# A change to a kernel

A Trainium2 kernel in raw Bass. Each change is traced through the code before it is run; then its result is given, and at the end why.

## The inputs

From the reference program:

~~~python
D_MODEL = 1024
BATCH = 1
SEQ = 128
DEPTH = 4
DEC_BATCH = 1
DEC_SEQ = 512
PAST_LEN = 128
GRID_W = 64
N_MIXERS = 3
N_HEADS = 16
N_KV_HEADS = 4
HEAD_DIM = D_MODEL // N_HEADS
Q_PER_KV = N_HEADS // N_KV_HEADS
QKV_DIM = (N_HEADS + 2 * N_KV_HEADS) * HEAD_DIM
WINDOW = 128
BLOCK = 128
ROPE_THETA = 10000.0
POOL_WINDOWS = (2, 4, 8, 16)
N_POOL_GROUPS = 4
POOL_GROUP_DIM = D_MODEL // N_POOL_GROUPS
N_FFT_GROUPS = 4
FFT_GROUP_DIM = D_MODEL // N_FFT_GROUPS
D_FF = ((8 * D_MODEL // 3 + 127) // 128) * 128
CONV_W = 3
EPS = 1e-6
NEG_INF = -1e30
N_ATTN_LAYERS = (DEPTH + 2) // 3
N_POOL_LAYERS = (DEPTH + 1) // 3
N_FFT_LAYERS = DEPTH // 3
kernel_name = 'hybrid_diffusion_prefix_trunk_step'
_drawn_inputs = setup_inputs
def setup_inputs(seed: int = 0) -> dict:
    key = jax.random.key(seed)
    ks = jax.random.split(key, 24)
    def nrm(k, shape, scale=1.0):
        return jax.random.normal(k, shape, jnp.float32) * scale
    cache_shape = (DEC_BATCH, N_ATTN_LAYERS, PAST_LEN, N_KV_HEADS, HEAD_DIM)
    return {
        'x_prompt': nrm(ks[0], (BATCH, SEQ, D_MODEL)),
        'x_sample': nrm(ks[1], (DEC_BATCH, DEC_SEQ, D_MODEL)),
        'cache_k': nrm(ks[2], cache_shape),
        'cache_v': nrm(ks[3], cache_shape),
        'c': nrm(ks[4], (DEC_BATCH, D_MODEL)),
        'c_ctx': nrm(ks[5], (D_MODEL,)),
        'norm_mix': 1.0 + nrm(ks[6], (DEPTH, D_MODEL), 0.1),
        'norm_ffn': 1.0 + nrm(ks[7], (DEPTH, D_MODEL), 0.1),
        'ada_w': nrm(ks[8], (DEPTH, D_MODEL, 6 * D_MODEL), 0.5 * D_MODEL ** -0.5),
        'ada_b': nrm(ks[9], (DEPTH, 6 * D_MODEL), 0.02),
        'attn_w_qkv': nrm(ks[10], (N_ATTN_LAYERS, D_MODEL, QKV_DIM), D_MODEL ** -0.5),
        'attn_q_norm': 1.0 + nrm(ks[11], (N_ATTN_LAYERS, HEAD_DIM), 0.1),
        'attn_k_norm': 1.0 + nrm(ks[12], (N_ATTN_LAYERS, HEAD_DIM), 0.1),
        'attn_sink': nrm(ks[13], (N_ATTN_LAYERS, N_HEADS)),
        'attn_w_o': nrm(ks[14], (N_ATTN_LAYERS, N_HEADS * HEAD_DIM, D_MODEL), (N_HEADS * HEAD_DIM) ** -0.5),
        'pool_w': nrm(ks[15], (N_POOL_LAYERS, N_POOL_GROUPS, POOL_GROUP_DIM, POOL_GROUP_DIM), POOL_GROUP_DIM ** -0.5),
        'pool_scale': 1.0 + nrm(ks[16], (N_POOL_LAYERS, D_MODEL), 0.1),
        'fnet_w': nrm(ks[17], (N_FFT_LAYERS, D_MODEL, D_MODEL), D_MODEL ** -0.5),
        'ffn_w_in': nrm(ks[18], (DEPTH, D_MODEL, 2 * D_FF), D_MODEL ** -0.5),
        'ffn_conv_w': nrm(ks[19], (DEPTH, CONV_W, 2 * D_FF), CONV_W ** -0.5),
        'ffn_conv_b': nrm(ks[20], (DEPTH, 2 * D_FF), 0.02),
        'ffn_w_out': nrm(ks[21], (DEPTH, D_FF, D_MODEL), D_FF ** -0.5),
    }
def setup_inputs(seed=0):
    import zlib
    import numpy as np
    out = dict(_drawn_inputs(seed))
    spreads = {}
    factors = {'cache_k': 3.174, 'attn_q_norm': 8.0, 'attn_sink': 8.0, 'ffn_conv_b': 5.079}
    for name, (base, spread) in spreads.items():
        noise = np.random.default_rng([zlib.crc32(name.encode()), seed]).standard_normal(out[name].shape)
        drawn = base * np.exp(spread * noise) if base else spread * noise
        out[name] = __import__('jax').numpy.asarray(drawn.astype(out[name].dtype))
    for name, factor in factors.items():
        out[name] = (out[name] * factor).astype(out[name].dtype)
    return out
~~~

## The kernel

This version passes the check below. Parts that the changes do not touch are left out, as marked.

~~~python
from contextlib import ExitStack
import numpy as np
import concourse.bass as bass
from concourse import mybir
F32 = mybir.dt.float32
F32R = mybir.dt.float32r
ALU = mybir.AluOpType
ACT = mybir.ActivationFunctionType
P = 128
D = 1024
KT = D // P
LAT, CTX = 512, 128
LAT0, CTX0 = 1, 514
NT = 644
NH = NT // 2
DEPTH = 4
KINDS = ("attn", "pool", "fnet", "attn")
HD = 64
# ... lines 19 to 21 left out
HALF = FT // 2
AW = 256
NCH = 6 * D // AW
CT = AW // P
# ... lines 26 to 29 left out
POOL_SPAN = [(max(P * b - REACH, 0), min(P * (b + 1) + REACH, LAT)) for b in range(LAT // P)]
POOL_AT = (0, P + REACH, P + REACH, 2 * P + 3 * REACH, 3 * P + 4 * REACH)
POOL_COLS = 4 * P + 4 * REACH
MIX_UNITS = {"attn": 20, "pool": 0, "fnet": 8}
FFN_UNITS = 2 * (2 * HALF + KT)
# ... lines 35 to 40 stand in the diff
RMS0 = [sum(2 + (10 if k == "attn" else 0) for k in KINDS[:i]) for i in range(DEPTH)]
STREAMS = ((LAT0, LAT, 0), (CTX0, CTX, 1))
class Chain:
    def __init__(self, eng, sem):
        self.eng, self.sem, self.n, self.off = eng, sem, 0, 0
# ... lines 46 to 54 left out
def build(nc, t):
    with ExitStack() as ctx:
        def sb(name, shape, dt=F32, stack=None):
            return (stack or ctx).enter_context(nc.sbuf_tensor(name, shape, dt))
        def sem(name):
            return ctx.enter_context(nc.semaphore(name))
        x = sb("x", [P, KT, NT])
        h_hi = sb("h_hi", [P, KT, NT], F32R)
        h_lo = sb("h_lo", [P, KT, NT], F32R)
        w_raw = [sb(f"w_raw{s}", [P, HALF, P]) for s in range(2)]
        w_hi = [sb(f"w_hi{s}", [P, HALF, P], F32R) for s in range(2)]
# ... lines 66 to 71 stand in the diff
        gains = sb("gains", [P, DEPTH, 2, KT, 2])
        gain_now = sb("gain_now", [P, KT, 2])
        pool_scale = sb("pool_scale", [P, KT, 2])
        pool_gate = sb("pool_gate", [P, KT, 2])
        conv = sb("conv", [P, DEPTH * 2 * FT, 4])
# ... lines 77 to 80 left out
        ones = sb("ones", [P, 1])
        two_heads = sb("two_heads", [P, 2])
        ident = sb("ident", [P, P])
# ... lines 84 to 89 stand in the diff
        with ExitStack() as a:
            sq = [sb(f"sq{s}", [P, NT], F32, a) for s in range(2)]
            sq_sum = sb("sq_sum", [P, NT], F32, a)
# ... lines 93 to 139 left out
        ps = ctx.enter_context(nc.psum_tensor("ps", [P, 8, 512], F32))
        INV_LAT, INV_CTX = 4, 5
        SUMS = slice(256, 266)
        ADA_APART = ps[:, 6, 0:AW], ps[:, 7, 0:CT * ROW_COLS]
# ... lines 144 to 169 left out
        hh_made = sem("hh_made")
        hl_made = sem("hl_made")
        cond_made = sem("cond_made")
# ... lines 173 to 179 stand in the diff
        conv_done = sem("conv_done")
        silu_made = sem("silu_made")
        prod_made = sem("prod_made")
# ... lines 183 to 222 left out
        def explicit(layer, second):
            return KINDS[layer] in ("pool", "fnet") and not second
        def halves(ap):
# ... lines 226 to 231 stand in the diff
        for layer, kind in enumerate(KINDS):
            if kind == "attn":
                a = layer // 3
                units += [(KT, t["w_qkv"], 12 * a + n) for n in range(12)]
                units += [(KT, t["w_o"], KT * a + n) for n in range(KT)]
            elif kind == "fnet":
                units += [(KT, t["w_fnet"], n) for n in range(KT)]
            for half in range(2):
                units += [(KT, t["w_in"], (2 * layer + half) * 2 * HALF + n) for n in range(2 * HALF)]
                units += [(HALF, t["w_out"], (2 * layer + half) * KT + n) for n in range(KT)]
        assert len(units) == UNIT0[DEPTH]
        COND_CONSTS = ((cond_act, "cond"), (pick, "pick"))
        CONSTS = ((ada_bias, "ada_bias"), (gains, "gains"), (pool_scale, "pool_scale"),
# ... lines 245 to 251 left out
        KEYS = ((128, 384), (0, 384), (0, 384), (0, 256), (128, 256))
        BLOCKS = ((1, 2, 3), (0, 1, 2, 3), (0, 1, 2, 3), (0, 1, 3), (1,))
        WORK = [(nb, tile) for nb in range(5) for tile in range(KT)]
        def chunk_of_work(layer, w):
            c = FIRST_CHUNKS + w // 2 - 1
            return c if layer == 0 and w % 2 == 0 and FIRST_CHUNKS <= c < NCH else None
        def out_bank(layer, w):
            return ps[:, 6 + (w % 2 if layer else 0), 0:P]
        block = ctx.enter_context(nc.Block())
        @block.sync
        def _(sp):
            def load_unit(u, par, k, src):
                if not isinstance(u, int) or u >= 2:
                    sp.wait_ge(lo_made, u - 1)
                sp.dma_start(w_raw[par][:, 0:k, :], src).then_inc(raw_in[par], 16)
            def load_units(u0, n):
                for u in range(u0, u0 + n):
                    k, arr, row = units[u]
# ... lines 270 to 277 stand in the diff
                return arr[bass.ds(row, 1)].rearrange("a p (k c) -> p (a k) c", k=k)
            def load_first(c):
                sp.dma_start(first_w[c - 2][:], chunk_rows(c)).then_inc(first_in[c - 2], 16)
            for dst, src in COND_CONSTS:
                sp.dma_start(dst[:], t[src]).then_inc(cond_in, 16)
            sp.dma_start(x[:], t["x"]).then_inc(x_in, 16)
            for c in range(2):
                load_chunk(c, c, chunk_rows(c))
            for c in range(2, 4):
                load_first(c)
            for dst, src in CONSTS:
                sp.dma_start(dst[:], t[src]).then_inc(const_in, 16)
            for c in range(4, 6):
                load_first(c)
# ... lines 292 to 298 stand in the diff
                    load_units(u0, 2)
                    sp.wait_ge(unit_done, u0)
                a = layer // 3
                if kind == "attn":
                    for dst, src in ((rope_cos[:], t["rope_cos"]), (rope_sin[:], t["rope_sin"]),
                                     (band[:], t["band"]), (ck[:], t["cache_k"][a]), (cv[:], t["cache_v"][a])):
                        sp.dma_start(dst, src).then_inc(stage_in, 16)
                elif kind == "fnet":
                    sp.dma_start(tab_raw[:, 0:6, :], t["dft"][4:10].rearrange("k p c -> p k c")).then_inc(tab_in[1], 16)
                    sp.dma_start(ctx_tab[:], t["dft_ctx"]).then_inc(ctx_tab_in, 16)
                for n in range(MIX_UNITS[kind]):
                    if n >= 2:
                        load_units(u0 + n, 1)
                    if layer == 0 and n in (2, 3):
                        load_chunk(FIRST_CHUNKS + n - 2, n % 2, chunk_rows(FIRST_CHUNKS + n - 2))
                    if kind == "attn" and n == 13:
                        sp.wait_ge(qk_ready, 10 * (a + 1))
                        sp.wait_ge(qkv_out, 12 * (a + 1))
                        sp.dma_start(t["new_k"][a], qkv[:, K0:K0 + 2, CTX0:CTX0 + CTX]).then_inc(out_sent, 16)
                        sp.dma_start(t["new_v"][a], qkv[:, V0:V0 + 2, CTX0:CTX0 + CTX]).then_inc(out_sent, 16)
                        if layer == 0:
                            for c in range(FIRST_CHUNKS + 2, NCH):
                                load_chunk(c, c % 2, chunk_rows(c))
                if layer + 1 < DEPTH and KINDS[layer + 1] == "pool":
                    sp.wait_ge(o_done, 40 * (a + 1))
                    sp.dma_start(pool_tab[:], t["pool_tab"]).then_inc(pool_in, 16)
                for half in range(2):
                    ub = u0 + MIX_UNITS[kind] + half * (2 * HALF + KT)
                    up_row = (2 * layer + half) * 2 * HALF
                    if half and layer + 1 < DEPTH and KINDS[layer + 1] == "fnet":
# ... lines 329 to 353 stand in the diff
                sp.dma_start(t["y"][:, o, :], x[:, o, :]).then_inc(out_sent, 16)
            sp.wait_ge(out_sent, 16 * (4 + KT))
        @block.gpsimd
        def _(pool):
# ... lines 358 to 368 left out
            for layer in range(DEPTH):
                for second in (False, True):
                    m = 2 * layer + second
                    for kk in range(1, KT):
# ... lines 373 to 375 left out
                        pool.tensor_tensor(sq_sum[:], sq_sum[:], sq[kk % 2][:], ALU.add).then_inc(sq_added, 1)
                    if KINDS[layer] == "attn" and not second:
# ... lines 378 to 381 left out
                        for w in range(w0, w0 + 40):
                            nb, tile = WORK[w - w0]
                            end = KEYS[nb][1] if nb == 4 else 512
# ... lines 385 to 392 left out
        def _(pe):
            def unit(u, par, k, rhs, ready=None, prior=None, middle=None):
                pe.wait_ge(lo_made, u + 1)
                if prior is None or not isinstance(prior, int) or prior > 0:
                    pe.wait_ge(taken[par], prior)
                for kk in range(k):
                    if middle and kk == k // 2:
                        middle()
                    if ready:
                        ready(kk)
                    b_hi, b_lo = rhs(kk)
                    for n, (w, b) in enumerate(((w_hi, b_hi), (w_hi, b_lo), (w_lo, b_hi))):
                        for hf in range(2):
                            mm = pe.matmul(ps[:, 2 * par + hf, 0:NH], w[par][:, kk, :],
                                           b[:, hf * NH:(hf + 1) * NH],
                                           start=(kk == 0 and n == 0), stop=(kk == k - 1 and n == 2))
                mm.then_inc(unit_done, 1)
            def h_tiles(kk):
# ... lines 411 to 413 left out
            def unit_pair(u, layer, second):
                def tile(s, kk):
# ... lines 416 to 420 left out
                    for n, (w, b) in enumerate(((w_hi, h_hi), (w_hi, h_lo), (w_lo, h_hi))):
                        for hf in range(2):
                            mm = pe.matmul(ps[:, 2 * s + hf, 0:NH], w[s][:, kk, :],
                                           b[:, kk, hf * NH:(hf + 1) * NH],
                                           start=(kk == 0 and n == 0), stop=(kk == KT - 1 and n == 2))
                    if kk == KT - 1:
                        mm.then_inc(unit_done, 1)
# ... lines 428 to 437 left out
            def block_sums(src, sel, cols):
                for tb in range(5):
                    at = TOKEN_BLOCKS[tb]
                    c0 = SUMS.start + 2 * tb
                    mm = pe.matmul(ps[:, INV_CTX, c0:c0 + cols], src[:, at:at + P], sel, start=True, stop=True)
                return mm
            def turn_back(r):
                pe.wait_ge(inv_made, r + 1)
                for tb in range(5):
                    out = ps[:, INV_LAT, tb * P:(tb + 1) * P] if tb < 4 else ps[:, INV_CTX, 0:P]
                    mm = pe.transpose(out, inv_wide[:, tb, :], ident[:])
                mm.then_inc(inv_turned, 1)
# ... lines 450 to 466 left out
            def chunk_turn(c):
                return c // 2 if c < 2 else c // 2 - (FIRST_CHUNKS - 2) // 2
            def ada_multiply(batch, b, par, turn, out=ADA_APART):
                if batch == 0 and b >= 2:
                    weights = first_w[b - 2]
                    pe.wait_ge(first_in[b - 2], 16)
                else:
                    weights = ada_w[par]
                    pe.wait_ge(ada_in[par], turn * 16 + 16)
                first = isinstance(b, int) and b == 0
                if first and batch:
                    pe.wait_ge(ada_row, batch)
                    pe.wait_ge(ada_done, batch)
                for r in range(2):
                    for j in range(4):
                        mm = pe.matmul(out[0][32 * j:32 * j + 32, :],
# ... lines 483 to 489 stand in the diff
                    mm = pe.matmul(out[1][:, n * ROW_COLS:(n + 1) * ROW_COLS], ada_rows[:, n * P:(n + 1) * P],
                                   pick[:], start=True, stop=True)
                mm.then_inc(ada_col, 1)
# ... lines 493 to 495 left out
            for c in range(FIRST_CHUNKS):
                ada_multiply(0, c, c % 2, chunk_turn(c))
            ada_turn(0)
            pe.wait_ge(const_in, 16 * len(CONSTS))
            for layer, kind in enumerate(KINDS):
# ... lines 501 to 504 left out
                if kind == "attn":
# ... lines 506 to 513 left out
                    for v in range(2):
                        if v or a:
                            pe.wait_ge(v_ready, 2 * a + v)
                        for tb in range(5):
                            at = TOKEN_BLOCKS[tb]
                            mm = pe.transpose(ps[:, 6 + tb // 4, (tb % 4) * P:(tb % 4 + 1) * P],
                                              qkv[:, V0 + v, at:at + P], ident[:])
                        mm.then_inc(v_turned, 1)
# ... lines 522 to 526 left out
                    def scores(w):
# ... lines 528 to 532 left out
                        for hd in range(2):
# ... lines 534 to 538 left out
                            mm = pe.matmul(out[:, lo:hi], q, qkv[rows, K0 + ga, first:first + hi - lo],
                                           start=True, stop=True)
                            if nb < 4:
                                mm = pe.matmul(out[:, 384:512], q, ck[rows, ga, :], start=True, stop=True)
                            mm.then_inc(s_done, 1)
                    def turn(w):
                        nb, _ = WORK[w - w0]
                        for hd in range(2):
# ... lines 547 to 551 left out
                            for b in BLOCKS[nb]:
                                mm = pe.transpose(ps[:, 4 + hd, b * P:(b + 1) * P],
                                                  prob[w % 3][:, hd, b * P:(b + 1) * P], ident[:])
                            mm.then_inc(t_done, 1)
                    def values(w):
# ... lines 557 to 561 left out
                        for b in BLOCKS[nb]:
                            for hd in range(2):
                                kv = slice(HD * (2 * ga + hd), HD * (2 * ga + hd + 1))
                                v = cv[:, kv] if b == 3 else v_tok[:, nb - 1 + b, kv]
                                mm = pe.matmul(out_bank(layer, w)[HD * hd:HD * hd + HD, :], v,
                                               probT[w % 2][hd][:, b * P:(b + 1) * P],
                                               start=(b == BLOCKS[nb][0]), stop=(b == BLOCKS[nb][-1]))
                        mm.then_inc(o_done, 1)
# ... lines 570 to 585 left out
                elif kind == "pool":
                    def group_product(n):
                        par, g = n % 2, n // 2
# ... lines 589 to 593 left out
                        for tb in range(5):
                            at = TOKEN_BLOCKS[tb]
                            for kk in range(2):
                                mm = pe.matmul(ps[:, 4 + 2 * par + tb // 4, (tb % 4) * P:(tb % 4 + 1) * P],
                                               h_whole[:, 2 * g + kk, at:at + P], ada_w[0][:, n, kk * P:(kk + 1) * P],
                                               start=(kk == 0), stop=(kk == 1))
                        mm.then_inc(z_done, 1)
                    def pooling(n):
                        par, g = n % 2, n // 2
# ... lines 603 to 608 left out
                        for tb in range(5):
                            t0, t1 = POOL_SPAN[tb] if tb < 4 else (0, CTX)
                            mm = pe.matmul(ps[:, 2 * par + tb // 4, t0:t1], z[par][:, tb * P:(tb + 1) * P],
                                           pool_tab[:, g, POOL_AT[tb]:POOL_AT[tb] + t1 - t0],
                                           start=(tb in (0, 4)), stop=(tb in (3, 4)), skip_group_check=True)
                        mm.then_inc(pool_done, 1)
# ... lines 615 to 619 left out
                else:
                    pe.wait_ge(tabl_made, 2)
                    for g in range(4):
                        for tb in range(5):
# ... lines 624 to 634 left out
                            for kk in range(2):
                                for n, (hx, tab) in enumerate(((h_hi, tab_hi), (h_hi, tab_lo), (h_lo, tab_hi))):
                                    mm = pe.matmul(ps[:, 4 + tb % 4, :], hx[:, 2 * g + kk, at:at + P],
                                                   tab[:, kk, :], start=(kk == 0 and n == 0),
                                                   stop=(kk == 1 and n == 2))
                            mm.then_inc(ft_mm, 1)
# ... lines 641 to 644 left out
                        for c in range(2):
                            if g:
                                pe.wait_ge(ftl_made, 6 * (g - 1) + 4 + c + 1)
                            for tb in range(4):
                                for part in range(2):
                                    col = part * 256 + c * P
                                    for n, (ab, tab) in enumerate(((ab_hi, tab_hi), (ab_hi, tab_lo),
                                                                   (ab_lo, tab_hi))):
                                        pe.matmul(ps[:, 2 * c, :], ab[:, tb, col:col + P],
# ... lines 654 to 656 left out
                            for part in range(2):
                                col = part * 256 + c * P
                                mm = pe.matmul(ps[:, 2 * c + 1, 0:CTX], ab_ctx[:, col:col + P],
                                               ctx_tab[:, part * P:part * P + P], start=(part == 0),
                                               stop=(part == 1))
                            mm.then_inc(ft_mm, 1)
# ... lines 663 to 699 stand in the diff
                            u = i * 2 + (ub + 2 * HALF + 2 + n)
                            unit(u, n, HALF, f_tiles, None, i + (ub + 2 * HALF + 2) // 2)
        @block.scalar
        def _(act):
            def split_hi(u, par, k, turn):
                if not isinstance(u, int) or u >= 2:
                    act.wait_ge(unit_done, u - 1)
                act.wait_ge(raw_in[par], turn * 16 + 16)
                act.activation(w_hi[par][:, 0:k, :], w_raw[par][:, 0:k, :], ACT.Copy).then_inc(hi_made, 1)
# ... lines 709 to 734 left out
            def root(i, done, used, scale, cols):
# ... lines 736 to 738 left out
                act.activation(rms[:, :, 0:cols],
                               ps[:, INV_CTX, SUMS].rearrange("p (b c) -> p b c", c=2)[:, :, 0:cols], ACT.Sqrt,
                               bias=eps[:, 0:1], scale=scale).then_inc(rms_made, 1)
            def gained(layer, second, tiles):
                m = 2 * layer + second
                shift = 24 if second else 0
                for kk in tiles:
# ... lines 746 to 748 left out
                    for at, n, cnd in STREAMS:
                        op = act.activation(h_hi[:, kk, at:at + n], x[:, kk, at:at + n], ACT.Identity,
                                            scale=gain_now[:, kk, cnd:cnd + 1])
# ... lines 752 to 772 left out
            act.activation(cond_act[:], cond_act[:], ACT.Silu).then_inc(cond_made, 1)
# ... lines 774 to 778 left out
            for layer, kind in enumerate(KINDS):
                u0 = UNIT0[layer]
                norm(layer, False, 1 if layer and not explicit(layer, False) else 0)
                if kind == "attn":
# ... lines 783 to 803 left out
                    def exps(w):
# ... lines 805 to 808 left out
                        for hd in range(2):
                            st = stat[:, w % 2, hd, :]
                            act.wait_ge(max_made, 2 * w + hd + 1)
                            act.activation(prob[w % 3][:, hd, lo:hi + 1], prob[w % 3][:, hd, lo:hi + 1], ACT.Exp,
                                           bias=st[:, 1:2], scale=HD ** -0.5,
                                           accum_out=st[:, 2:3]).then_inc(exp_made, 1)
# ... lines 815 to 848 left out
                if kind == "fnet":
# ... lines 850 to 852 left out
                    for g in range(4):
                        for tb in range(5):
                            act.wait_ge(ft_mm, 7 * g + tb + 1)
                            act.activation(ab_hi[:, tb, :] if tb < 4 else ab_ctx[:], ps[:, 4 + tb % 4, :],
                                           ACT.Copy).then_inc(fth_made, 1)
                        for c in range(2):
                            act.wait_ge(ft_mm, 7 * g + 5 + c + 1)
                            act.activation(h_hi[:, 2 * g + c, LAT0:LAT0 + LAT], ps[:, 2 * c, :], ACT.Copy)
                            act.activation(h_hi[:, 2 * g + c, CTX0:CTX0 + CTX], ps[:, 2 * c + 1, 0:CTX],
# ... lines 862 to 864 left out
                if kind != "pool":
                    for n in range(KT):
                        if n == KT - 1:
                            act.wait_ge(unit_done, u0 + MIX_UNITS[kind])
                            gained(layer, True, (0,))
# ... lines 870 to 875 stand in the diff
                    act.wait_ge(taken[par], half_u + 1)
                    act.wait_ge(conv_done, v + 1)
                    act.wait_ge(prod_made, pair + 1)
                    for at, n, cnd in STREAMS:
                        op = act.activation(u_pad[par][:, at + 1:at + 1 + n], scaled[par][:, at:at + n],
                                            ACT.Identity, bias=scaled[par][:, SH0 + cnd:SH0 + cnd + 1])
                    op.then_inc(u_padded, 1)
                    act.wait_ge(u_padded, v + 1)
                    act.wait_ge(cond_made, 1)
                    act.activation(conv_out[par][:], u_pad[par][:, 1:NT + 1], ACT.Identity,
                                   bias=conv[:, v, 3:4] if isint else conv[:, bass.ds(v, 1), 3],
                                   scale=conv[:, v, 1:2] if isint else conv[:, bass.ds(v, 1), 1]
                                   ).then_inc(conv_init, 1)
                    if par == 0:
                        act.wait_ge(conv_done, v + 3)
                        act.activation(gate_act[:], conv_out[0][:], ACT.Silu).then_inc(silu_made, 1)
                for half in range(2):
                    ub = u0 + MIX_UNITS[kind] + half * (2 * HALF + KT)
                    v0 = (2 * layer + half) * 2 * HALF
# ... lines 895 to 923 left out
                if layer + 1 < DEPTH and KINDS[layer + 1] == "fnet":
# ... lines 925 to 927 left out
        def _(dve):
            own = Chain(dve, dve_own)
            def split_lo(u, par, k):
                dve.wait_ge(hi_made, u + 1)
                dve.tensor_tensor(w_lo[par][:, 0:k, :], w_raw[par][:, 0:k, :], w_hi[par][:, 0:k, :].bitcast(F32),
                                  ALU.subtract).then_inc(lo_made, 1)
            def split_next(u):
# ... lines 935 to 944 stand in the diff
                tiles = slice(CT * c0, CT * (c0 + n_chunks))
                dve.tensor_tensor(mods[layer % 2][:, tiles, :].rearrange("p (b n) c -> p b n c", n=CT), cols,
                                  ada_bias[:, layer, tiles, :].rearrange("p (b n) c -> p b n c", n=CT),
                                  ALU.add).then_inc(ada_done, 1)
            def invert(r, cols):
# ... lines 950 to 954 left out
                dve.tensor_copy(inv_wide[:].rearrange("p b (c n) -> p b c n", c=cols),
                                inv_rms[:, :, 0:cols].unsqueeze(3).broadcast_to((P, 5, cols, P // cols))
                                ).then_inc(inv_made, 1)
# ... lines 958 to 964 stand in the diff
                dve.wait_ge(gain_made, m + 1)
                if KINDS[layer] == "pool" and not second:
                    own.link(dve.tensor_tensor(pool_gate[:], md[:, 16:16 + KT, :], pool_scale[:], ALU.mult))
            def gained_low(layer, second, tiles):
                m = 2 * layer + second
                shift = 24 if second else 0
                for kk in tiles:
                    dve.wait_ge(hh_made, KT * m + kk + 1)
                    if kk == 0:
                        dve.tensor_tensor(h_lo[:, :, SH0:NT], mods[layer % 2][:, shift:shift + KT, :],
                                          h_hi[:, :, SH0:NT].bitcast(F32), ALU.subtract)
                    for at, n, cnd in STREAMS:
# ... lines 977 to 981 left out
            def norm(layer, second, first=0):
# ... lines 983 to 993 left out
                dve.tensor_copy(rstd[:, CTX0:CTX0 + CTX], ps[:, INV_CTX, 0:CTX]).then_inc(rstd_made, 1)
# ... lines 995 to 1018 left out
            def rescale(u, par):
                dve.wait_ge(unit_done, u + 1)
                dve.tensor_tensor(halves(scaled[par][:]), product(par), halves(rstd[:]),
                                  ALU.mult).then_inc(taken[par], 1)
            def update(u, par, o, gate):
# ... lines 1024 to 1033 left out
                op.then_inc(taken[par], 1)
            dve.wait_ge(const_in, 16 * len(CONSTS))
            own.link(dve.tensor_scalar(neg_sink[:], sink[:], -1.0, None, ALU.mult))
            dve.tensor_scalar(sink_col[:], sink[:], HD ** 0.5, None, ALU.mult).then_inc(sink_scaled, 1)
# ... lines 1038 to 1041 left out
            for layer, kind in enumerate(KINDS):
# ... lines 1043 to 1057 left out
                if kind == "attn":
# ... lines 1059 to 1061 left out
                    def rotate(i):
# ... lines 1063 to 1076 left out
                        dve.tensor_tensor(lat, lat, swapped[:], ALU.add).then_inc(qk_ready, 1)
# ... lines 1078 to 1087 left out
                    for v in range(2):
# ... lines 1089 to 1091 left out
                        dve.tensor_copy(v_tok[:, 4, v * P:(v + 1) * P], ps[:, 7, 0:P]).then_inc(v_ready, 1)
                    rotate(9)
                    w0 = 40 * a
                    def masked(w):
# ... lines 1096 to 1101 left out
                        for hd in range(2):
                            dve.wait_ge(s_done, 2 * w + hd + 1)
                            st = stat[:, w % 2, hd, :]
                            own.link(dve.tensor_tensor_reduce(
                                out=prob[w % 3][:, hd, lo:hi], in0=ps[:, 2 * (w % 2) + hd, lo:hi],
                                in1=band[:, lo:hi], scale=1.0, scalar=-3e38, op0=ALU.add, op1=ALU.max,
                                accum_out=st[:, 0:1]))
                            head = 8 * ga + 4 * hd + r
                            dve.tensor_scalar(st[:, 1:2], st[:, 0:1], -(HD ** -0.5), neg_sink[:, a, head:head + 1],
                                              ALU.mult, ALU.min).then_inc(max_made, 1)
                    def normed(w):
# ... lines 1113 to 1118 left out
                        for hd in range(2):
                            dve.tensor_scalar(prob[w % 3][:, hd, lo:hi], prob[w % 3][:, hd, lo:hi],
                                              st[:, hd, 5:6], None, ALU.mult).then_inc(p_ready, 1)
# ... lines 1122 to 1138 left out
                    if layer == 0:
                        dve.wait_ge(ada_done, 2)
# ... lines 1141 to 1147 left out
                else:
# ... lines 1149 to 1170 left out
                    else:
                        for g in range(4):
                            if g < 2:
                                normed_tiles(layer, (2 * g + 4, 2 * g + 5))
                            for n in (2 * g, 2 * g + 1):
                                dve.wait_ge(pool_done, n + 1)
                                for at, m, cnd in STREAMS:
                                    op = dve.scalar_tensor_tensor(x[:, n, at:at + m], ps[:, 2 * (n % 2) + cnd, 0:m],
                                                                  gate[:, n, cnd:cnd + 1], x[:, n, at:at + m],
                                                                  ALU.mult, ALU.add)
                                op.then_inc(pool_taken, 1)
                norm(layer, True, 0 if kind == "pool" else 1)
                gate = mods[layer % 2][:, 40:40 + KT, :]
# ... lines 1184 to 1190 stand in the diff
                    split_lo(u + 2, par, k_next)
                    dve.wait_ge(conv_init, v + 1)
                    own.link(dve.scalar_tensor_tensor(conv_out[par][:], u_pad[par][:, 0:NT], cw(0),
                                                      conv_out[par][:], ALU.mult, ALU.add))
                    dve.scalar_tensor_tensor(conv_out[par][:], u_pad[par][:, 2:NT + 2], cw(2), conv_out[par][:],
                                             ALU.mult, ALU.add).then_inc(conv_done, 1)
                    if par == 1:
                        dve.wait_ge(silu_made, pair + 1)
                        dve.wait_ge(conv_done, v + 3)
                        dve.wait_ge(fl_made, pair + 1)
                        dve.tensor_tensor(prod[:], gate_act[:], conv_out[1][:], ALU.mult).then_inc(prod_made, 1)
                        dve.wait_ge(prod_made, pair + 2)
                        if isint:
                            fh, fl = f_hi[:, tile, :], f_lo[:, tile, :]
                        else:
# ... lines 1206 to 1235 stand in the diff
                            gain(layer + 1, False)
                        update(ud + n, n % 2, n, gate)
# ... lines 1238 to 1243 stand in the diff
    tok = np.arange(LAT)
    d = p % HD
    pos = np.where((d // 32 == 0)[:, None], (tok // 64)[None], (tok % 64)[None]).astype(f)
# ... lines 1247 to 1254 left out
    for g, w in enumerate(WINDOWS):
        for n, blocks in ((LAT, (0, 1, 3)), (CTX, (4,))):
            src, dst = np.arange(n)[:, None], np.arange(n)[None]
            first, end = np.clip(dst - w // 2, 0, n), np.clip(dst + w - w // 2, 0, n)
            mean = np.where((src >= first) & (src < end), (1.0 / (end - first)).astype(f), f(0)) - (src == dst)
            for b in blocks:
                t0, t1 = POOL_SPAN[b] if b < 4 else (0, CTX)
# ... lines 1262 to 1282 left out
def lay_out(i):
# ... lines 1284 to 1300 left out
    cond[:, :, ROW_COLS - 2] = i["c"][0].reshape(KT, P).T
    cond[:, :, ROW_COLS - 1] = i["c_ctx"].reshape(KT, P).T
    heads = [8 * (tl // 4) + 4 * hd + tl % 4 for tl in range(KT) for hd in range(2)]
    qcols = np.concatenate([np.arange(HD * h, HD * h + HD) for h in heads])
    cols = np.concatenate([np.arange(D + 256, D + 512), np.arange(D, D + 256), qcols])
    pairs = [n for j in range(FT) for n in (j, FT + j)]
    w_in = unit_rows(i["ffn_w_in"], KT).reshape(DEPTH, 2 * FT, P, KT * P)[:, pairs].reshape(-1, P, KT * P)
    conv = np.concatenate([i["ffn_conv_w"], i["ffn_conv_b"][:, None]], 1)
    conv = column(conv)[:, :, :, pairs].transpose(0, 1, 3, 2).reshape(P, DEPTH * 2 * FT, 4)
    head_gain = np.stack([np.tile(i["attn_q_norm"], (1, 2)), np.tile(i["attn_k_norm"], (1, 2))], -1)
    ck = i["cache_k"][0].reshape(2, P, 2, P).transpose(0, 3, 2, 1)
# ... lines 1312 to 1318 stand in the diff
        "w_qkv": unit_rows(i["attn_w_qkv"][:, :, cols], KT),
        "w_o": unit_rows(i["attn_w_o"][:, qcols], KT),
        "w_pool": unit_rows(i["pool_w"][0], 2).transpose(1, 0, 2).reshape(P, KT, 2 * P),
        "w_fnet": unit_rows(i["fnet_w"], KT),
        "w_in": w_in,
        "w_out": unit_rows(i["ffn_w_out"].reshape(DEPTH, 2, HALF * P, D), HALF),
        "conv": conv,
        "head_gain": head_gain.transpose(1, 0, 2),
        "sink": np.broadcast_to(i["attn_sink"], (P, 2, NHEADS)),
        "cache_k": ck,
        "cache_v": i["cache_v"][0].reshape(2, P, 256),
# ... lines 1330 to 1347 left out
~~~

## The check

Each version is built for the chip and then run in the instruction-level simulator with its race detector on. The run must end, and the outputs must be finite and agree with the reference within bounds. A version can fail by a data race, a semaphore race, a deadlock, NaN or inf, wrong values, a read of memory that it has not written, or a refusal by the build. The simulator fills memory that was never written with NaN and refuses most reads of bytes that still belong to an earlier tile. The race detector takes semaphore waits and drains, with what follows from them, as order. Queue order serves between TensorE's matmuls and transposes, except in the row-tile case below; on another engine it does not order a compute instruction's write after an earlier compute instruction's read, whatever the distance. It also counts as data races, when nothing orders them, two engines on one PSUM bank and 32-partition quadrant, reads included; two matmuls from different row tiles of one tiling mode into one bank and quadrant; and two Pool instructions in which different Q7 cores both read or both write the same 16 partitions, the cores being counted from each operand's start partition. A wait on an engine's compute instruction covers its earlier compute instructions. Most reads of SBUF or PSUM bytes last written under another tensor's name are refused, padding included.

## Change 1, to the kernel above

~~~diff
--- before.py
+++ after.py
@@ -35,6 +35,7 @@
 FIRST_CHUNKS = 2 * D // AW
 COND_COLS = 62
 ROW_COLS = 32
+TURNS0 = (NCH - FIRST_CHUNKS + 2) // 2
 SH0 = NT - 2
 UNIT0 = [sum(MIX_UNITS[k] + FFN_UNITS for k in KINDS[:i]) for i in range(DEPTH + 1)]
 SQ0 = [sum(2 * KT + (10 if k == "attn" else 0) for k in KINDS[:i]) for i in range(DEPTH)]
@@ -66,6 +67,7 @@
         w_lo = [sb(f"w_lo{s}", [P, HALF, P], F32R) for s in range(2)]
         ada_w = [sb(f"ada_w{s}", [P, KT, AW]) for s in range(2)]
         ada_rows = sb("ada_rows", [P, AW])
+        cond_wide = sb("cond_wide", [P, 2, D])
         cond_act = sb("cond_act", [P, KT, COND_COLS])
         mods = [sb(f"mods{s}", [P, 48, 2]) for s in range(2)]
         ada_bias = sb("ada_bias", [P, DEPTH, 48, 2])
@@ -84,6 +86,7 @@
         pick = sb("pick", [P, ROW_COLS])
         eps = sb("eps", [P, 1])
         u_pad = [sb(f"u_pad{s}", [P, NT + 2]) for s in range(2)]
+        dots = sb("dots", [P, 2, 2])
         rstd = sb("rstd", [P, NT])
         rms = sb("rms", [P, 5, 2])
         inv_rms = sb("inv_rms", [P, 5, 2])
@@ -173,7 +176,9 @@
         ada_in = [sem(f"ada_in{s}") for s in range(2)]
         first_in = [sem(f"first_in{c}") for c in range(2, FIRST_CHUNKS)]
         cond_in = sem("cond_in")
-        ada_mm = sem("ada_mm")
+        wide_in = sem("wide_in")
+        wide_made = sem("wide_made")
+        ada_used = sem("ada_used")
         ada_row = sem("ada_row")
         ada_col = sem("ada_col")
         ada_done = sem("ada_done")
@@ -226,6 +231,8 @@
             return ap.rearrange("p (a b) -> p a b", a=2)
         def z_product(s):
             return ps[:].rearrange("p b n -> p (b n)")[:, (4 + 2 * s) * 512:(4 + 2 * s) * 512 + 5 * P]
+        def row_tile(s):
+            return ada_w[s][:].rearrange("p k c -> p (k c)")[:, 0:D]
         def product(s):
             return ps[:, 2 * s:2 * s + 2, 0:NH]
         units = []
@@ -270,8 +277,13 @@
                     load_unit(u, u % 2, k, arr[row].rearrange("p (k c) -> p k c", k=k))
             def load_chunk(c, par, src):
                 if not isinstance(c, int) or c >= 2:
-                    sp.wait_ge(ada_mm, c - 1)
+                    sp.wait_ge(ada_used, c - 1)
                 sp.dma_start(ada_w[par][:], src).then_inc(ada_in[par], 16)
+            def load_tile(n, par):
+                sp.wait_ge(ada_used, n + (NCH - 1))
+                row = t["ada_t"][n] if isinstance(n, int) else \
+                    t["ada_t"][bass.ds(n, 1)].rearrange("a p k -> p (a k)")
+                sp.dma_start(row_tile(par), row).then_inc(ada_in[par], 16)
             def chunk_rows(c):
                 return t["ada_w"][c].rearrange("p (k c) -> p k c", k=KT)
             def looped(arr, k, row):
@@ -292,7 +304,8 @@
             load_units(0, 2)
             for c in range(6, FIRST_CHUNKS):
                 load_first(c)
-            sp.wait_ge(ada_mm, FIRST_CHUNKS)
+            sp.dma_start(cond_wide[:], t["cond_wide"]).then_inc(wide_in, 16)
+            sp.wait_ge(ada_used, FIRST_CHUNKS)
             for layer, kind in enumerate(KINDS):
                 u0 = UNIT0[layer]
                 if layer and kind != "pool":
@@ -329,25 +342,30 @@
                         sp.wait_ge(pool_done, KT)
                         sp.dma_start(tab_raw[:, 6:10, :],
                                      t["dft"][0:4].rearrange("k p c -> p k c")).then_inc(tab_in[0], 16)
-                    c0 = NCH * (layer + 1) + half * NCH // 2
+                    t0 = 48 * layer + 24 * half
+                    more = layer + 1 < DEPTH
                     with sp.Fori(0, HALF // 2) as i:
                         for n in range(4):
                             load_unit(i * 4 + (ub + n), n % 2, KT, looped(t["w_in"], KT, i * 4 + (up_row + n)))
-                            if n % 2 and layer + 1 < DEPTH:
+                            if n % 2 == 0 and more:
                                 if kind == "pool":
                                     sp.wait_ge(pool_done, KT)
-                                c = i * 2 + (c0 + n // 2)
-                                load_chunk(c, n // 2, looped(t["ada_w"], KT, c))
+                                load_tile(i * 2 + (t0 + n // 2), n // 2)
                     load_units(ub + 2 * HALF - 2, 2)
-                    if layer + 1 < DEPTH:
-                        for c in range(c0 + HALF - 1, c0 + HALF + 1):
-                            load_chunk(c, c % 2, chunk_rows(c))
-                    with sp.Fori(0, KT // 2) as i:
-                        for n in range(2):
-                            load_unit(i * 2 + (ub + 2 * HALF + n), n, HALF,
-                                      looped(t["w_out"], HALF, i * 2 + ((2 * layer + half) * KT + n)))
+                    for n in range(4):
+                        load_units(ub + 2 * HALF + n, 1)
+                        if more and n < 2:
+                            load_tile(t0 + 10 + n, n)
+                    for n in range(4, KT):
+                        load_units(ub + 2 * HALF + n, 1)
+                        if more:
+                            for m in range(2):
+                                load_tile(t0 + 2 * (n - 4) + 12 + m, m)
+                    if more:
+                        for m in range(4):
+                            load_tile(t0 + 20 + m, m % 2)
                     if half and layer + 1 < DEPTH and KINDS[layer + 1] == "pool":
-                        sp.wait_ge(ada_mm, NCH * (layer + 2))
+                        sp.wait_ge(ada_used, NCH + 48 * (layer + 1))
                         sp.dma_start(ada_w[0][:], t["w_pool"]).then_inc(w_pool_in, 16)
             for o in range(KT):
                 wait_taken(sp, UNIT0[DEPTH] - KT + o)
@@ -483,7 +501,7 @@
                                        cond_act[:, 4 * r + j, bass.ds(b * 2, ROW_COLS)],
                                        weights[:, 4 * r + j, :], start=(first and r == 0), stop=(r == 1),
                                        skip_group_check=True)
-                mm.then_inc(ada_mm, 1)
+                mm.then_inc(ada_used, 1)
             def ada_turn(batch, out=ADA_APART):
                 pe.wait_ge(ada_row, batch + 1)
                 for n in range(CT):
@@ -663,37 +681,21 @@
                     pe.wait_ge(ftl_made, 24)
                     for n in range(KT):
                         unit(u0 + n, n % 2, KT, h_tiles, None, (u0 + n) // 2)
-                last = layer + 1 == DEPTH
                 for half in range(2):
                     ub = u0 + MIX_UNITS[kind] + half * (2 * HALF + KT)
-                    c0 = NCH * (layer + 1) + half * NCH // 2
                     fl0 = (2 * layer + half) * HALF
                     if half == 0:
                         unit_pair(ub, layer, True)
                     else:
                         unit(ub, 0, KT, h_tiles, None, ub // 2)
                         unit(ub + 1, 1, KT, h_tiles, None, ub // 2)
-                    batch = 2 + 2 * layer + half
-                    if not last:
-                        ada_multiply(batch, 0, 0, chunk_turn(c0))
-                    if last:
-                        with pe.Fori(0, HALF // 2) as i:
-                            for n in range(4):
-                                u = ub + 2 + n
-                                unit(i * 4 + u, n % 2, KT, h_tiles, None, i * 2 + u // 2)
-                    else:
-                        for n in range(2, 2 * HALF):
-                            unit(ub + n, n % 2, KT, h_tiles, None, (ub + n) // 2)
-                            if n % 2 and n < 2 * HALF - 1:
-                                b = n // 2
-                                ada_multiply(batch, b, b % 2, chunk_turn(c0 + b))
-                        ada_multiply(batch, HALF - 1, (HALF - 1) % 2, chunk_turn(c0 + HALF - 1))
-                        ada_multiply(batch, HALF, HALF % 2, chunk_turn(c0 + HALF))
+                    with pe.Fori(0, HALF // 2) as i:
+                        for n in range(4):
+                            u = ub + 2 + n
+                            unit(i * 4 + u, n % 2, KT, h_tiles, None, i * 2 + u // 2)
                     def gated(kk):
                         pe.wait_ge(fl_made, fl0 + kk + 2)
                     unit(ub + 2 * HALF, 0, HALF, f_tiles, gated, (ub + 2 * HALF) // 2)
-                    if not last:
-                        ada_turn(batch)
                     unit(ub + 2 * HALF + 1, 1, HALF, f_tiles, None, (ub + 2 * HALF) // 2)
                     with pe.Fori(0, KT // 2 - 1) as i:
                         for n in range(2):
@@ -870,6 +872,9 @@
                         split_next(u0 + MIX_UNITS[kind] - KT + n)
                         square_tile(layer, True, n)
                     norm(layer, True, 1)
+                if layer == 0:
+                    act.wait_ge(wide_in, 16)
+                    act.activation(cond_wide[:], cond_wide[:], ACT.Silu).then_inc(wide_made, 1)
                 def up_step(u, par, half_u, pair, v, k_next):
                     isint = isinstance(v, int)
                     split_hi(u + 2, par, k_next, half_u + 1)
@@ -935,10 +940,25 @@
                 if u + 2 < len(units):
                     split_lo(u + 2, u % 2, units[u + 2][0])
             def ada_copy(batch, end, out=ADA_APART):
-                dve.wait_ge(ada_mm, end)
+                dve.wait_ge(ada_used, end)
                 if batch:
                     dve.wait_ge(ada_col, batch)
                 dve.tensor_copy(ada_rows[:], out[0]).then_inc(ada_row, 1)
+            def ada_dot(turn, par):
+                dve.wait_ge(ada_in[par], turn * 16 + 16 * (TURNS0 + 1))
+                dve.wait_ge(ada_used, turn * 2 + (NCH + par))
+                if par == 0:
+                    dve.wait_ge(ada_done, turn + 2)
+                for cnd in range(2):
+                    op = dve.tensor_tensor_reduce(
+                        out=ps[:, 6 - 2 * cnd:8 - 2 * cnd, :].rearrange("p b n -> p (b n)"), in0=row_tile(par), in1=cond_wide[:, cnd, :],
+                        scale=1.0, scalar=0.0, op0=ALU.mult, op1=ALU.add, accum_out=dots[:, par, cnd:cnd + 1])
+                op.then_inc(ada_used, 1)
+            def ada_put(turn, tile, layer):
+                dve.wait_ge(ada_used, turn * 2 + (NCH + 2))
+                tiles = slice(tile, tile + 2) if isinstance(tile, int) else bass.ds(tile, 2)
+                dve.tensor_tensor(mods[layer % 2][:, tiles, :], dots[:], ada_bias[:, layer, tiles, :],
+                                  ALU.add).then_inc(ada_done, 1)
             def ada_add(batch, layer, c0, n_chunks, out=ADA_APART):
                 dve.wait_ge(ada_col, batch + 1)
                 cols = out[1].rearrange("p (n b c) -> p b n c", n=CT, c=2)[:, 0:n_chunks, :, :]
@@ -958,7 +978,7 @@
             def gain(layer, second):
                 m = 2 * layer + second
                 md = mods[layer % 2]
-                dve.wait_ge(ada_done, m + 1 if layer == 0 else 2 * layer + 1 + second)
+                dve.wait_ge(ada_done, m + 1 if layer == 0 else 12 * (2 * layer - 1 + second) + 2)
                 sc = 32 if second else 8
                 dve.scalar_tensor_tensor(gain_now[:], md[:, sc:sc + KT, :], 1.0,
                                          gains[:, layer, int(second), :, :], ALU.add, ALU.mult).then_inc(gain_made, 1)
@@ -1184,7 +1204,7 @@
                 last = layer + 1 == DEPTH
                 if kind == "attn":
                     dve.wait_ge(out_sent, 32 * (layer // 3 + 1))
-                def up_step(u, par, v, pair, tile, k_next, batch=None):
+                def up_step(u, par, v, pair, tile, k_next, dot=None):
                     isint = isinstance(v, int)
                     cw = (lambda n: conv[:, v, n:n + 1]) if isint else (lambda n: conv[:, bass.ds(v, 1), n])
                     rescale(u, par)
@@ -1206,30 +1226,41 @@
                             fh, fl = (ff[:, bass.ds(tile, 1), :].rearrange("p a n -> p (a n)") for ff in (f_hi, f_lo))
                         own.link(dve.tensor_scalar(fh, prod[:], 1.0, None, ALU.mult))
                         dve.tensor_tensor(fl, prod[:], fh.bitcast(F32), ALU.subtract).then_inc(fl_made, 1)
-                        if batch is not None:
-                            ada_copy(batch, (batch + 1) * (NCH // 2))
+                    elif dot is not None:
+                        turn, slot, tile = dot
+                        ada_dot(turn, slot)
+                        if slot:
+                            ada_put(turn, tile, layer + 1)
                 for half in range(2):
                     ub = u0 + MIX_UNITS[kind] + half * (2 * HALF + KT)
                     v0 = (2 * layer + half) * 2 * HALF
-                    batch = 2 + 2 * layer + half
+                    t0 = 48 * layer + 24 * half
+                    more = not last
                     with dve.Fori(0, HALF // 2) as i:
                         own.enter(i, 6)
                         for n in range(4):
                             up_step(i * 4 + (ub + n), n % 2, i * 4 + (v0 + n), i * 2 + (v0 + n) // 2,
-                                    i * 2 + n // 2, KT)
+                                    i * 2 + n // 2, KT,
+                                    (i + t0 // 2, n // 2, i * 2 + 24 * half) if more else None)
                     own.leave(HALF // 2)
                     for n in range(2 * HALF - 2, 2 * HALF):
-                        up_step(ub + n, n % 2, v0 + n, (v0 + n) // 2, n // 2, HALF, None if last else batch)
+                        up_step(ub + n, n % 2, v0 + n, (v0 + n) // 2, n // 2, HALF)
                     ud = ub + 2 * HALF
+                    def ada_pair(turn, tile):
+                        for m in range(2):
+                            ada_dot(turn, m)
+                        ada_put(turn, tile, layer + 1)
                     for n in range(2):
                         update(ud + n, n, n, gate)
                         split_next(ud + n)
-                        if n == 0 and not last:
-                            ada_add(batch, layer + 1, half * NCH // 2, NCH // 2)
+                        if more:
+                            ada_pair(t0 // 2 + 5 + n, 24 * half + 10 + 2 * n)
                     with dve.Fori(0, KT // 2 - 2) as i:
                         for n in range(2):
                             update(i * 2 + (ud + 2 + n), n, i * 2 + (2 + n), gate)
                             split_lo(i * 2 + (ud + 4 + n), n, HALF)
+                            if more:
+                                ada_pair(i * 2 + (t0 // 2 + 7 + n), i * 4 + (24 * half + 14 + 2 * n))
                     early = half and not last and not explicit(layer + 1, False)
                     for n in range(KT - 2, KT):
                         if early and n == KT - 1:
@@ -1238,6 +1269,8 @@
                         if early and n == KT - 1:
                             gained_low(layer + 1, False, (0,))
                         split_next(ud + n)
+                        if more and n == KT - 2:
+                            ada_pair(t0 // 2 + 11, 24 * half + 22)
 def shape_constants():
     f = np.float32
     p = np.arange(P)
@@ -1312,7 +1345,9 @@
     out = {
         "x": token_columns(i["x_sample"][0], i["x_prompt"][0]),
         "cond": cond,
-        "ada_w": i["ada_w"].reshape(DEPTH, KT, P, NCH, AW).transpose(0, 3, 2, 1, 4).reshape(-1, P, KT * AW),
+        "cond_wide": np.broadcast_to(np.stack([i["c"][0], i["c_ctx"]]), (P, 2, D)),
+        "ada_t": i["ada_w"][1:].transpose(0, 2, 1).reshape(-1, P, D),
+        "ada_w": i["ada_w"][0].reshape(KT, P, NCH, AW).transpose(2, 1, 0, 3).reshape(NCH, P, KT * AW),
         "ada_bias": twice(column(i["ada_b"])),
         "gains": twice(np.stack([column(i["norm_mix"]), column(i["norm_ffn"])], 2)),
         "pool_scale": twice(column(i["pool_scale"])[:, 0]),
~~~

### Trace

1. Hunks in order.
   - `TURNS0` is added: (24 - 8 + 2)//2 = 9.
   - SBUF `cond_wide` [P,2,1024] and `dots` [P,2,2] are added.
   - Semaphore `ada_mm` becomes `ada_used`; `wide_in` and `wide_made` are new.
   - `row_tile(s)` is the first 1024 columns of `ada_w[s]`.
   - SP: `load_tile` is new. `cond_wide` is loaded once. The FFN load loop interleaves tiles, the w_out loads are unrolled, and the `w_pool` wait becomes `NCH + 48 * (layer + 1)`.
   - PE: batches 2 and up leave the FFN. Up units run in a loop in every layer.
   - ACT: Silu on `cond_wide` in layer 0.
   - DVE: `ada_dot` (PSUM banks 6-7 and 4-5) and `ada_put` are new. The `gain` count changes. `up_step` takes `dot`. The down steps call `ada_pair`.
   - Host: `cond_wide` and `ada_t` are added, and `ada_w` holds layer 0 only.

2. Host layout. `i["ada_w"][1:].transpose(0, 2, 1).reshape(-1, P, D)` gives 144 tiles; tile 48*layer + n holds columns 128n..128n+127 of layer+1, with k along the row in natural order. `np.stack([i["c"][0], i["c_ctx"]])` matches that k order, and cnd 0 is the latent stream as in `cond`. The result `dots[p, par, cnd]` fits `mods[:, tiles, :]` of [P,2,2]. Layer 0's `ada_w` becomes (NCH, P, KT*AW), matching `chunk_rows`.

3. Is `cond_wide` read before its Silu is done? No line waits on `wide_made`. The first dot sits in `up_step` after `dve.wait_ge(conv_init, v + 1)`, and that ACT instruction follows the Silu on the ACT queue. A wait on an engine's compute instruction covers its earlier compute instructions, so the chain holds. The Silu itself waits `wide_in` 16.

4. Do banks 4-7 collide with another engine? FFN units write `ps[:, 2 * par + hf, 0:NH]`, banks 0-3. The norm before the FFN ends with DVE copying `ps[:, INV_CTX, 0:CTX]` out. `ADA_APART` and attention's value banks come earlier. The next norm's sums need x tile 7, updated after the last `ada_pair`. The Trainium skill raises a collision only for one bank and quadrant, and none is seen here. Dot against dot on one bank: `dve.wait_ge(ada_used, turn * 2 + (NCH + par))` waits for the preceding dot each time.

5. Operands of `ada_dot`: two fp32 SBUF inputs starting at partition 0, fp32 output into PSUM, accumulator in SBUF. The skill allows 4-byte VectorE writes to PSUM. The `dots` reuse waits `ada_done >= turn + 2`; turn 0 needs 2 (layer 0's two batches), turn 1 needs 3 (one put). `ada_put` waits `turn * 2 + (NCH + 2)`, both dots of its turn. These close.

6. `ada_in` counts: per slot, layer 0 has chunks 0/1 plus 16 more over two slots, 9 transfers. Turn 0 waits 16*10 = 160, the tenth. Turn 11 waits 336, the twenty-first. Correct.

7. Slot reuse: tile n waits `ada_used >= n + 23`. n=0 needs 23 (chunk 22, slot 0), n=1 needs 24 (chunk 23), n=12 needs 35 (tiles 0..10 used). Correct. `own.enter(i, 6)` still fits: four convolution links and two `fh` links per trip; the new code adds none.

8. SP against DVE, first half of layer 0, t0 = 0, ud = ub + 22. Loop trip 0: units ub, tile 0, ub+1, ub+2, tile 1, ub+3. DVE trip 0 uses tile 0 in step 0 and tile 1 in step 2. Trip 4 ends with tiles 8 and 9. Then SP: ub+20, ub+21, ud, tile 10, ud+1, tile 11, ud+2, ud+3, ud+4, tiles 12, 13, ud+5, tiles 14, 15, ud+6, tiles 16, 17, ud+7, tiles 18, 19, then 20-23. DVE: update ud, split ud+2, pair 10/11; update ud+1, split ud+3, pair 12/13; loop splits ud+4..ud+7 with pairs 14/15 to 20/21; then update ud+6, split ud+8, pair 22/23. Does unit ud+8 arrive? SP gets past tiles 22 and 23 once 20 and 21 are used, and then the second half's first `load_unit` loads it before its first tile. No cycle in this half.

9. The same end in the second half of layer 0, t0 = 24. Here SP has, after tiles 44..47, the block
   `sp.wait_ge(ada_used, NCH + 48 * (layer + 1))`, that is 72, then the `w_pool` DMA. Only afterwards does SP enter layer 1. Layer 1 is "pool", so `if layer and kind != "pool"` skips the early `load_units(u0, 2)`; with no mixer units, the first unit of layer 1 is loaded by `load_unit(i * 4 + (ub + n), ...)` in its FFN loop. That unit is ud+8 of this half.

10. Who raises `ada_used` to 72? 24 from PE, then one per dot. Before the last pair, tiles 0..45 have been used: 24 + 46 = 70. The remaining two come from `ada_pair(t0 // 2 + 11, 24 * half + 22)`, placed after `split_next(ud + n)` at n = KT-2 = 6.

11. What does `split_next(ud + 6)` need? `if u + 2 < len(units): split_lo(u + 2, ...)`, so `dve.wait_ge(hi_made, ud + 9)`. That count needs ACT's `split_hi(ud + 8, ...)`, which waits `raw_in[par]` for unit ud+8. The DMA for it is issued by SP behind the wait for 72. Could it have been issued earlier? The unit loads printed before the layer loop are only `load_units(0, 2)`, and `load_units(ub + 2 * HALF + n, 1)` stops at ud+7. So SP waits for DVE's last pair, DVE waits for ACT's split, and ACT waits for SP's load: a closed ring, on every schedule. Before the change, the wait was for PE multiplies that finished before the down units, so it did not depend on this split.

12. Remaining places. `gain` of layer 1 waits 12 + 2 = 14 for tiles 0-23 and 26 for the rest, which is right. The pool-layer tile loads wait `pool_done` before overwriting `w_pool`. SBUF grows by about 8 KiB; several allocations are left out, so a total cannot be formed.

13. Weighing: the space total is the only open risk before the run, and nothing printed shows an overflow. Layer 0's dots and puts are ordered. The ring at the end of layer 0 is certain once reached, with `ada_used` stopped at 70 against 72. The forecast is a deadlock between SP, ACT and DVE before `w_pool` is loaded.

Verdict before the run: it deadlocks (chance of passing: 3 in 100).

### Result

The version deadlocked.

~~~text
DeadlockException: Deadlock detected!
simulate(): machine quiescent with 7 timeline(s) still parked — deadlock:
  Core 0: DVE waits for ACT, ACT waits for SP, SP waits for DVE.
  The program has branches, so an instruction said to be still to come may never run.
  Core 0: DVE is stuck at I-17401 (TensorTensor, kernel.py:937): hi_made (Sem105) is 80 and must be >= 81. ACT I-13154 (Activation, kernel.py:710) would add 1, but ACT is stuck at it; 91 more instructions would add to it.
  Core 0: ACT is stuck at I-13154 (Activation, kernel.py:710): raw_in0 (Sem103) is 640 and must be >= 656. SP I-406 (DMACopy, kernel.py:273) would add 16, but comes 5 instructions after I-389, where SP is stuck; 55 more instructions would add to it.
  Core 0: SP is stuck at I-389 (DMACopy, kernel.py:369): ada_used (Sem140) is 70 and must be >= 72. DVE I-21833 (ISA, kernel.py:953) would add 1, but comes 5 instructions after I-17401, where DVE is stuck; 49 more instructions would add to it.
  Core 0: PE is stuck at I-5069 (EventSemaphore, just before kernel.py:460): sq_added (Sem112) is 19 and must be >= 21. PL I-1255 (TensorTensor, kernel.py:394) would add 1, but comes 1 instruction after I-1254, where PL is stuck; 36 more instructions would add to it.
  Core 0: PL is stuck at I-1254 (EventSemaphore, just before kernel.py:394): sq_made (Sem111) is 32 and must be >= 33. ACT I-13157 (Activation, kernel.py:727) would add 1, but comes 2 instructions after I-13154, where ACT is stuck; 47 more instructions would add to it.
~~~

## Trying a fix

Step 11's ring: `hi_made` 80 of 81, `raw_in0` 640 of 656, `ada_used` 70 of 72. The last `ada_pair` must precede `split_next(ud + n)`. A second ring follows: layer 1's `pool_done` wait now precedes unit ub+1's load, which `split_next(ud + 7)` needs; tile loads belong after odd units.

~~~diff
--- before.py
+++ after.py
@@ -348,5 +348,5 @@
                         for n in range(4):
                             load_unit(i * 4 + (ub + n), n % 2, KT, looped(t["w_in"], KT, i * 4 + (up_row + n)))
-                            if n % 2 == 0 and more:
+                            if n % 2 and more:
                                 if kind == "pool":
                                     sp.wait_ge(pool_done, KT)
@@ -1269,7 +1269,7 @@
                         if early and n == KT - 1:
                             gained_low(layer + 1, False, (0,))
-                        split_next(ud + n)
                         if more and n == KT - 2:
                             ada_pair(t0 // 2 + 11, 24 * half + 22)
+                        split_next(ud + n)
 def shape_constants():
     f = np.float32
~~~

The last pair needs only tiles 46 and 47, admitted at 69 and 70, so `ada_used` reaches 72 before the split of unit ud+8. Both first units of layer 1 then load before `pool_done`. Tiles after odd units wait only for dots of the preceding trip, so no new ring appears. No count or allocation changes; races or wrong values in layers 1 to 3, which the run never reached, remain the main risk. Chance of passing: 85 in 100.

The patched version passed the check.

The run confirms both moves together, without a chip run; neither hunk was tested alone. The patch cures the fault; each tile load in the up loop comes one unit later, though only the pool layer needs that. "must precede" is too strong: loading unit ud+8 ahead of SP's wait for 72 would also serve. "only for dots of the preceding trip" omits the pool layer's `pool_done`, and in a first trip the tiles wait for dots before the loop, tiles 0 and 1 for PE multiplies. "never reached" is false: PE and Pool stood in layer 1's norm.

## Why change 1 failed

The deciding rule comes from the code: a wait must not need an increment that lies behind it. It holds for the count of dots and, at the entry to the pool layer, for `pool_done`. Before the change, PE multiplies issued ahead of the down units met the wait on `ada_mm`, and `n % 2` let both first units load before `pool_done`. Semaphores and in-order queues would hang a chip too.

The trace in hindsight. Steps 9 to 11 decided it, and the message confirms each link.

Step 12 passed over one place. It notes that the pool-layer tile loads wait for `pool_done`, but not that layer 1's second unit is loaded behind that wait while layer 0's last split needs it. Step 13's "only open risk" overlooks the same ring. Its link from `pool_done` back to that split rests partly on left-out lines. This second ring was never run by itself; the patched version does not have it.

The space doubt in steps 12 and 13 is settled, since the version built and ran. Step 4 rests partly on left-out lines for the norm and attention banks. The failing run left the later layers' banks and counts untested; the patched version passed with them.

To carry over. When work that a DMA queue waits for moves to another engine, or a wait moves ahead of a load, check whether the awaited increment needs, directly or through other engines, a load issued behind the wait. Repeat the check at each layer boundary for every prefetched unit, since one ring can hide another.
